# A change to a kernel

A Trainium2 kernel in Tile for eight cores. Each change is traced through the code before it is run; then its result is given, and at the end why.

## The inputs

From the reference program:

~~~python
D_MODEL = 2048
BATCH = 1
SEQ = 512
DEPTH = 1
RW_HEADS = 16
RW_HEAD = 64
RW_DIM = RW_HEADS * RW_HEAD
DECAY_LORA = 96
ICLR_LORA = 96
GATE_LORA = 256
GN_EPS = 64e-5
ATT_HEADS = 16
ATT_KV_HEADS = 4
ATT_GROUP = ATT_HEADS // ATT_KV_HEADS
ATT_HEAD = 64
ATT_Q_DIM = ATT_HEADS * ATT_HEAD
ATT_KV_DIM = ATT_KV_HEADS * ATT_HEAD
WINDOW = 128
BLOCK = 128
D_FF = 5632
CONV_W = 3
RMS_EPS = 1e-6
NEG_BIG = -1e30
RW_SHIFT_COLS = 3 * RW_DIM + DECAY_LORA + ICLR_LORA + GATE_LORA
ATT_COLS = ATT_Q_DIM + 2 * ATT_KV_DIM
GATE_COLS = 2 * D_MODEL
IN_COLS = RW_SHIFT_COLS + ATT_COLS + GATE_COLS
kernel_name = "hybrid_rwkv7_swa_gated_convffn"
_drawn_inputs = setup_float32
def setup_float32(seed: int = 0) -> dict:
    key = jax.random.key(0)
    ks = jax.random.split(key, 26)
    f32 = jnp.float32
    L = DEPTH
    nrm = lambda k, shape, s: jax.random.normal(k, shape, f32) * s
    return {
        "x": nrm(ks[0], (BATCH, SEQ, D_MODEL), 1.0),
        "norm1_g": 1.0 + nrm(ks[1], (L, D_MODEL), 0.02),
        "w_in": nrm(ks[2], (L, D_MODEL, IN_COLS), D_MODEL ** -0.5),
        "rw_mu": jax.random.uniform(ks[3], (L, RW_SHIFT_COLS), f32),
        "rw_w0": jax.random.uniform(ks[4], (L, RW_DIM), f32, -6.0, -1.0),
        "rw_w2": nrm(ks[5], (L, DECAY_LORA, RW_DIM), 0.1 * DECAY_LORA ** -0.5),
        "rw_a0": nrm(ks[6], (L, RW_DIM), 0.5),
        "rw_a2": nrm(ks[7], (L, ICLR_LORA, RW_DIM), ICLR_LORA ** -0.5),
        "rw_g2": nrm(ks[8], (L, GATE_LORA, RW_DIM), GATE_LORA ** -0.5),
        "rw_k_k": 0.85 + nrm(ks[9], (L, RW_DIM), 0.02),
        "rw_k_a": 1.0 + nrm(ks[10], (L, RW_DIM), 0.02),
        "rw_r_k": nrm(ks[11], (L, RW_HEADS, RW_HEAD), 0.1),
        "rw_gn_w": 1.0 + nrm(ks[12], (L, RW_DIM), 0.02),
        "rw_gn_b": nrm(ks[13], (L, RW_DIM), 0.02),
        "q_norm_g": 1.0 + nrm(ks[14], (L, ATT_HEAD), 0.02),
        "k_norm_g": 1.0 + nrm(ks[15], (L, ATT_HEAD), 0.02),
        "attn_sinks": nrm(ks[16], (L, ATT_HEADS), 0.5),
        "w_branch": nrm(ks[17], (L, RW_DIM + ATT_Q_DIM, D_MODEL), RW_DIM ** -0.5),
        "w_out": nrm(ks[18], (L, D_MODEL, D_MODEL), D_MODEL ** -0.5),
        "norm2_g": 1.0 + nrm(ks[19], (L, D_MODEL), 0.02),
        "w_up": nrm(ks[20], (L, D_MODEL, 2 * D_FF), D_MODEL ** -0.5),
        "conv_w": nrm(ks[21], (L, CONV_W, 2 * D_FF), CONV_W ** -0.5),
        "conv_b": nrm(ks[22], (L, 2 * D_FF), 0.02),
        "w_down": nrm(ks[23], (L, D_FF, D_MODEL), D_FF ** -0.5),
    }
def setup_float32(seed=0):
    import zlib
    import numpy as np
    out = dict(_drawn_inputs(seed))
    spreads = {}
    factors = {'norm1_g': 4.031,
     'rw_w2': 64.0,
     'rw_k_k': 200.0,
     'rw_k_a': 8.0,
     'rw_gn_w': 200.0,
     'rw_gn_b': 200.0,
     'q_norm_g': 200.0,
     'k_norm_g': 200.0,
     'attn_sinks': 31.4,
     'norm2_g': 32.272,
     'conv_b': 32.296}
    for name, (base, spread) in spreads.items():
        noise = np.random.default_rng([zlib.crc32(name.encode()), seed]).standard_normal(out[name].shape)
        drawn = base * np.exp(spread * noise) if base else spread * noise
        out[name] = __import__('jax').numpy.asarray(drawn.astype(out[name].dtype))
    for name, factor in factors.items():
        out[name] = (out[name] * factor).astype(out[name].dtype)
    return out
def setup_inputs():
    return {k: jnp.asarray(v).astype(jnp.bfloat16) for k, v in setup_float32(0).items()}
~~~

## The kernel

This version passes the check below.

~~~python
import math
import numpy as np
import ml_dtypes
import concourse.bass as bass
from concourse import mybir
BF = mybir.dt.bfloat16
F32 = mybir.dt.float32
ALU = mybir.AluOpType
ACT = mybir.ActivationFunctionType
AX = mybir.AxisListType
G8 = [list(range(8))]
CORES = ("core_a", "core_b", "hbm")
NEG = -1e30
T = 512
HT = 256
LN_C = -0.5 * math.exp(-0.5)
def input_shard_spec():
    last2 = (None, CORES)
    last3 = (None, None, CORES)
    mid3 = (None, CORES, None)
    return {
        "w_branch": last3, "w_out": last3, "w_down": last3,
        "rw_w0": last2, "rw_a0": last2, "rw_k_k": last2, "rw_k_a": last2,
        "rw_gn_w": last2, "rw_gn_b": last2, "rw_r_k": mid3,
        "rw_w2": last3, "rw_a2": last3, "rw_g2": last3,
        "attn_sinks": last2, "norm2_g": last2,
    }
def _consts():
    p = np.arange(128)
    same = (p[:, None] // 64) == (p[None, :] // 64)
    eye = np.eye(128)
    strict_t = (same & (p[:, None] < p[None, :])).astype(float)
    incl_t = (same & (p[:, None] <= p[None, :])).astype(float)
    strict = strict_t.T
    blk = same.astype(float)
    t64 = lambda m: m[:, 0:64] + m[:, 64:128]
    cb = np.concatenate(
        [eye, t64(strict_t), t64(incl_t), t64(strict_t), t64(incl_t), t64(strict), t64(eye), blk, eye - blk / 64.0,
         np.ones((128, 128)), blk[:, [0, 64]]],
        axis=1,
    ).astype(ml_dtypes.bfloat16)
    d = (128 + p[:, None] - np.arange(256)[None, :]).astype(np.float32)
    ok = (d >= 0) & (d < 128)
    slopes = np.exp2(-8.0 * np.arange(1, 17, dtype=np.float32) / 16).astype(np.float32)
    al = np.where(ok[None], -slopes[:, None, None] * d[None], np.float32(NEG)).astype(np.float32)
    al = al.reshape(8, 2, 128, 256).transpose(0, 2, 1, 3).reshape(8 * 128, 512).copy()
    return cb, al, eye.astype(np.float32)
def kernel(tc, ins, outs):
    nc = tc.nc
    V, S, P, TE, SY = nc.vector, nc.scalar, nc.gpsimd, nc.tensor, nc.sync
    pid = SY.partition_id()
    kvh = pid // 2
    cb_np, al_np, eye_np = _consts()
    cb_d = nc.inline_tensor(cb_np, name="constbf")
    al_d = nc.inline_tensor(al_np, name="alibi")
    ey_d = nc.inline_tensor(eye_np, name="eyef")
    win = ins["w_in"][0].rearrange("(k p) c -> p k c", p=128)
    wup = ins["w_up"][0].rearrange("(k p) c -> p k c", p=128)
    with (
        tc.sbuf_pool(name="keep", bufs=1) as kp,
        tc.psum_pool(name="mm", bufs=2) as pmm,
        tc.psum_pool(name="rw", bufs=4) as prw,
        tc.psum_pool(name="at", bufs=2) as pat,
        tc.manual_schedule(engines={mybir.EngineType.SP}),
    ):
        bp_cm = tc.sbuf_pool(name="big", bufs=1)
        bp = bp_cm.__enter__()
        def big(shape, dt, name, kb):
            return bp.tile(list(shape), dt, name=name, tag=name, offset=int(kb * 1024))
        def mmt(shape=(128, 512), dt=F32):
            return pmm.tile(list(shape), dt, tag="mm", name="mmps")
        def rwt(shape=(128, 512), dt=F32):
            return prw.tile(list(shape), dt, tag="rw", name="rwps")
        def att_t(shape=(128, 512), dt=F32):
            return pat.tile(list(shape), dt, tag="at", name="atps")
        cb = kp.tile([128, 898], BF, name="cb")
        ident_t = kp.tile([128, 128], BF, name="ident")
        ident = ident_t[:]
        mask4 = cb[:, 128:384].rearrange("p (a t) -> p a t", t=64)
        masklow, eyec, blk, center, ones, hsel = (
            cb[:, 384:448], cb[:, 448:512], cb[:, 512:640], cb[:, 640:768], cb[:, 768:896], cb[:, 896:898])
        eyef = kp.tile([128, 128], F32, name="eyef")
        vg = kp.tile([16, 128], BF, name="vg")
        va = kp.tile([16, 128], BF, name="va")
        vm = kp.tile([4, 128], BF, name="vm")
        V.memset(vm[:], 0.0)
        xs = big([128, 4, 2048], BF, "xs", 48)
        xr = ins["x"][0].rearrange("(t p) d -> p t d", p=128)
        w_l = big([128, 16, 56], BF, "w_l", 88)
        w_r = big([128, 16, 128], BF, "w_r", 94)
        w_k = big([128, 16, 128], BF, "w_k", 90)
        w_v = big([128, 16, 128], BF, "w_v", 98)
        w_q = big([128, 16, 128], BF, "w_q", 80)
        w_kv = big([128, 16, 128], BF, "w_kv", 84)
        lw2 = kp.tile([56, 2, 128], BF, name="lw2")
        la2 = kp.tile([56, 3, 128], BF, name="la2")
        lg2 = kp.tile([56, 5, 128], BF, name="lg2")
        V.memset(la2[:], 0.0)
        V.memset(lg2[:], 0.0)
        w2, a2, g2 = ins["rw_w2"][0], ins["rw_a2"][0], ins["rw_g2"][0]
        alb = kp.tile([128, 2, 256], F32, name="alb")
        snk = kp.tile([128, 2], BF, name="snk")
        xo = kp.tile([128, 4, 256], BF, name="xo")
        vb = kp.tile([44, 128], BF, name="vb")
        w_b = big([128, 16, 256], BF, "w_b", 24)
        w_o = big([128, 16, 256], BF, "w_o", 32)
        w_u0 = big([128, 8, 2, 704], BF, "w_u0", 114)
        tiny = [lambda o=o, i=i: SY.dma_start(out=o, in_=i) for o, i in [
            (lw2[:, 0, :], w2[0:56, :]), (lw2[0:40, 1, :], w2[56:96, :]),
            (va[0:1, :], ins["rw_w0"][:, :]), (va[1:2, :], ins["rw_a0"][:, :]),
            (va[2:3, :], ins["rw_k_k"][:, :]), (va[3:4, :], ins["rw_k_a"][:, :]),
            (la2[40:56, 0, :], a2[0:16, :]), (la2[:, 1, :], a2[16:72, :]), (la2[0:24, 2, :], a2[72:96, :]),
            (va[4:5, :], ins["rw_gn_w"][:, :]), (va[5:6, :], ins["rw_gn_b"][:, :]),
            (va[6:7, :], ins["rw_r_k"].rearrange("a h d -> a (h d)")),
            (va[7:9, :], ins["norm2_g"][0].rearrange("(k p) -> k p", p=128)),
            (va[9:10, 0:64], ins["q_norm_g"][:, :]), (va[9:10, 64:128], ins["q_norm_g"][:, :]),
            (va[10:11, 0:64], ins["k_norm_g"][:, :]), (va[10:11, 64:128], ins["k_norm_g"][:, :]),
            (lg2[24:56, 0, :], g2[0:32, :]), (lg2[:, 1:5, :], g2[32:256, :].rearrange("(j p) c -> p j c", p=56)),
        ]]
        def some(n):
            for _ in range(n):
                tiny.pop(0)()
        SY.dma_start(out=ident, in_=cb_d[:, 0:128])
        SY.dma_start(out=vg[:], in_=ins["norm1_g"][0].rearrange("(k p) -> k p", p=128))
        for c in range(2):
            for t in range(2):
                SY.dma_start(out=xs[:, t, c * 1024:c * 1024 + 1024], in_=xr[:, t, c * 1024:c * 1024 + 1024])
        SY.dma_start(out=vm[0:3, :],
                     in_=ins["rw_mu"][0, 0:3072].rearrange("(j c) -> j c", c=1024)[:, bass.ds(pid * 128, 128)])
        SY.dma_start(out=vm[3:4, 0:56], in_=ins["rw_mu"][:, bass.ds(pid * 56 + 3072, 56)])
        SY.dma_start(out=w_l[:], in_=win[:, :, bass.ds(pid * 56 + 3072, 56)])
        SY.dma_start(out=eyef[:], in_=ey_d[:, :])
        SY.dma_start(out=w_k[:], in_=win[:, :, bass.ds(pid * 128 + 1024, 128)])
        some(2)
        SY.dma_start(out=w_r[:], in_=win[:, :, bass.ds(pid * 128, 128)])
        some(2)
        SY.dma_start(out=w_v[:], in_=win[:, :, bass.ds(pid * 128 + 2048, 128)])
        some(2)
        SY.dma_start(out=cb[:, 128:], in_=cb_d[:, 128:])
        SY.dma_start(out=xs[:, 2, :], in_=xr[:, 2, :])
        some(2)
        SY.dma_start(out=xs[:, 3, :], in_=xr[:, 3, :])
        some(5)
        SY.dma_start(out=w_q[:], in_=win[:, :, bass.ds(pid * 128 + 3520, 128)])
        some(3)
        SY.dma_start(out=w_kv[:, :, 0:64], in_=win[:, :, bass.ds(kvh * 64 + 4544, 64)])
        some(3)
        SY.dma_start(out=w_kv[:, :, 64:128], in_=win[:, :, bass.ds(kvh * 64 + 4800, 64)])
        SY.dma_start(out=alb[:].rearrange("p a b -> p (a b)"), in_=al_d[bass.ds(pid * 128, 128), :])
        SY.dma_start(out=snk[:], in_=ins["attn_sinks"][0:1, :].broadcast_to([128, 2]))
        SY.dma_start(out=xo[:], in_=xr[:, :, bass.ds(pid * 256, 256)])
        cw, cbi = ins["conv_w"][0], ins["conv_b"][0]
        bulk = []
        def load(out, in_):
            d = SY.dma_start(out=out, in_=in_)
            if len(bulk) >= 3:
                tc.add_manual_dep(d.ins, bulk[-3].ins.name,
                                  mybir.DependencyInfo(mybir.DependencyClass.Sync, mybir.DependencyReason.DATA))
            bulk.append(d)
        def late_loads():
            for w, n in ((w_b, "w_branch"), (w_o, "w_out")):
                for q in range(2):
                    load(w[:, 8 * q:8 * q + 8, :], ins[n][0].rearrange("(k p) c -> p k c", p=128)[:, 8 * q:8 * q + 8, :])
            for q in range(4):
                for g in range(2):
                    load(w_u0[:, 2 * q:2 * q + 2, g, :], wup[:, 2 * q:2 * q + 2, bass.ds(pid * 704 + g * 5632, 704)])
            for j in range(3):
                for g in range(2):
                    SY.dma_start(out=vb[j * 10 + g * 5:j * 10 + g * 5 + 5, :],
                                 in_=cw[j, bass.ds(pid * 704 + g * 5632, 640)].rearrange("(m c) -> m c", c=128))
                    SY.dma_start(out=vb[40 + j:41 + j, g * 64:g * 64 + 64],
                                 in_=cw[j:j + 1, bass.ds(pid * 704 + g * 5632 + 640, 64)])
            for g in range(2):
                SY.dma_start(out=vb[30 + g * 5:35 + g * 5, :],
                             in_=cbi[bass.ds(pid * 704 + g * 5632, 640)].rearrange("(m c) -> m c", c=128))
                SY.dma_start(out=vb[43:44, g * 64:g * 64 + 64],
                             in_=ins["conv_b"][:, bass.ds(pid * 704 + g * 5632 + 640, 64)])
        vcol = kp.tile([128, 32], F32, name="vcol")
        vgp = att_t((128, 16), BF)
        TE.transpose(vgp[:], vg[:], ident[0:16, 0:16])
        V.tensor_copy(vcol[:, 0:16], vgp[:])
        g1 = lambda k: vcol[:, k:k + 1]
        rmask = kp.tile([128, HT], F32, name="rmask")
        P.memset(rmask[:], 1.0)
        P.memset(rmask[:].rearrange("p (c t) -> p c t", t=64)[:, :, 0:1], 0.0)
        hT = big([128, 16, T], BF, "hT", 64)
        rstd = kp.tile([128, T], F32, name="rstd")
        ssq = kp.tile([128, 4], F32, name="ssq")
        junk = big([128, 2048], BF, "junk", 106)
        mhalf = kp.tile([128, 8], F32, name="mhalf")
        V.memset(mhalf[:], -0.5)
        half = kp.tile([128, 1], F32, name="half")
        V.memset(half[:], 0.5)
        lnc = kp.tile([128, 1], F32, name="lnc")
        V.memset(lnc[:], LN_C)
        def rsq_bcast(src, n, scale, add, name, alloc=rwt):
            s = kp.tile([128, 8], F32, name="rsq", tag="rsq" + name, bufs=1)
            sv = s[:, 0:2 * n]
            V.tensor_scalar(sv, src, scale, add, op0=ALU.mult, op1=ALU.add)
            P.tensor_tensor(sv, sv, mhalf[:, 0:2 * n], op=ALU.pow)
            X = kp.tile([128, (n + 1) // 2, 2, 128], F32, name="rsx", tag="rsx" + name[0], bufs=1)
            w = 128 // min(n, 2)
            for i in range(0, n, 2):
                c = min(n, 2)
                V.tensor_copy(X[:, i // 2].rearrange("p j (d t) -> p j d t", t=w),
                              sv.rearrange("p (j n) -> p j n", n=n)[:, :, i:i + c].unsqueeze(3).to_broadcast([128, 2, c, w]))
            outp = []
            for i in range(0, n, 2):
                ps = alloc((128, 2, 128))
                for j in range(2):
                    TE.transpose(ps[:, j, :], X[:, i // 2, j, :], eyef[:])
                outp.append(ps[:].rearrange("p j t -> p (j t)"))
            return outp
        def xprep(h):
            for k4 in range(4):
                ps = att_t((128, 4, HT), BF)
                for kk in range(4):
                    for j in range(2):
                        TE.transpose(ps[:, kk, j * 128:(j + 1) * 128],
                                     xs[:, 2 * h + j, (4 * k4 + kk) * 128:(4 * k4 + kk + 1) * 128], ident)
                d = hT[:, 4 * k4:4 * k4 + 4, h * HT:(h + 1) * HT]
                if k4 % 2 == 0:
                    V.tensor_tensor(d, ps[:], vcol[:, 4 * k4:4 * k4 + 4].unsqueeze(2).to_broadcast([128, 4, HT]), op=ALU.mult)
                else:
                    for kk in range(4):
                        k = 4 * k4 + kk
                        S.activation(d[:, kk, :], ps[:, kk, :], ACT.Copy, scale=g1(k))
            for j in range(2):
                t = 2 * h + j
                S.activation(junk[:], xs[:, t, :], ACT.Square, accum_out=ssq[:, t:t + 1])
            (ps,) = rsq_bcast(ssq[:, 2 * h:2 * h + 2], 1, 1.0 / 2048, 1e-6, "x", att_t)
            S.copy(rstd[:, h * HT:(h + 1) * HT], ps)
        xprep(0)
        mu_r, mu_k, mu_v, _, w0, a0, k_k, k_a, gn_w, gn_b, r_k = [vcol[:, 16 + i:17 + i] for i in range(11)]
        mu_l = vcol[0:56, 19:20]
        n2g = lambda a: vcol[:, 27 + a:28 + a]
        kgain = vcol[:, 30:31]
        vx = kp.tile([128, 12], F32, name="vx")
        om_r, om_k, om_v, om_l = vx[:, 0:1], vx[:, 1:2], vx[:, 2:3], vx[0:56, 3:4]
        w0h, a0h, omka, qgain = vx[:, 4:5], vx[:, 5:6], vx[:, 6:7], vx[:, 7:8]
        vps = att_t((128, 4), BF)
        TE.transpose(vps[:], vm[:], ident[0:4, 0:4])
        V.tensor_copy(vcol[:, 16:20], vps[:])
        V.tensor_scalar(vx[:, 0:4], vcol[:, 16:20], -1.0, 1.0, op0=ALU.mult, op1=ALU.add)
        def vectors():
            vps = att_t((128, 11), BF)
            TE.transpose(vps[:], va[0:11, :], ident[0:11, 0:11])
            V.tensor_copy(vcol[:, 20:31], vps[:])
            V.tensor_scalar(vx[:, 4:6], vcol[:, 20:22], 0.5, None, op0=ALU.mult)
            V.tensor_scalar(vx[:, 6:7], k_a, -1.0, 1.0, op0=ALU.mult, op1=ALU.add)
            V.tensor_scalar(vx[:, 7:8], vcol[:, 29:30], 0.125, None, op0=ALU.mult)
        def zmm(w, h, m=128, off=0):
            ps = mmt((128, HT))
            for k in range(16):
                TE.matmul(ps[0:m, :], w[:, k, off:off + m], hT[:, k, h * HT:(h + 1) * HT], start=k == 0, stop=k == 15)
            return ps
        zlast = kp.tile([128, 5], F32, name="zlast")
        V.memset(zlast[:], 0.0)
        hs = lambda h: slice(h * HT, (h + 1) * HT)
        zshift = {n: [kp.tile([128, HT], F32 if n == "k" else BF, name=f"zs_{n}{h}") for h in range(2)] for n in "rkvl"}
        def zrw(n, w, h, mu, om, m=128):
            ps = zmm(w, h, m)
            z = kp.tile([128, 1 + HT], F32, name="zb", tag="zb", bufs=2)
            i = "rkvl".index(n)
            V.tensor_copy(z[0:m, 0:1], zlast[0:m, i if h else 4:(i if h else 4) + 1])
            V.tensor_tensor(z[0:m, 1:1 + HT], ps[0:m, :], rstd[0:m, hs(h)], op=ALU.mult)
            t = kp.tile([128, HT], F32, name="zt", tag="zt", bufs=2)
            S.activation(t[0:m, :], z[0:m, 1:1 + HT], ACT.Copy, scale=om)
            V.scalar_tensor_tensor(zshift[n][h][0:m, :], z[0:m, 0:HT], mu, t[0:m, :], op0=ALU.mult, op1=ALU.add)
            if not h:
                V.tensor_copy(zlast[0:m, i:i + 1], z[0:m, HT:HT + 1])
            return zshift[n][h]
        def gather(out, src, pat, stream):
            with tc.collective(replica_groups=G8, shared_outs=[out], sems=1, stream=stream) as cc:
                (recv,) = cc.sems
                inc = cc.remote_dma_broadcast_einops(out, src, remote_sem=recv, repeat=pat)
                cc.wait_inc(recv, inc, acquire=[out])
        lall = [big([56, 8, HT], BF, f"lall{h}", 4 * h) for h in range(2)]
        zr, zk, zv = {}, {}, {}
        def zstage(h):
            if h:
                xprep(h)
            zl = zrw("l", w_l, h, mu_l, om_l, 56)
            gather(lall[h][:], zl[0:56, :], "R p f -> S p R f", "l")
            zk[h] = zrw("k", w_k, h, mu_k, om_k)
            zr[h] = zrw("r", w_r, h, mu_r, om_r)
            zv[h] = zrw("v", w_v, h, mu_v, om_v)
        zstage(0)
        vectors()
        rp_cm = tc.sbuf_pool(name="rwkv", bufs=1)
        rp = rp_cm.__enter__()
        pb = kp.tile([128, 8, 65], F32, name="pb")
        V.memset(pb[:, :, 0:1], 1.0)
        MQ = kp.tile([128, 8, 2, 128], BF, name="MQ")
        P.memset(MQ[:], 0.0)
        Hs = [None] + [kp.tile([128, 128], BF, name=f"H{c}", tag="H", bufs=3) for c in range(1, 9)]
        omine = [kp.tile([128, 2, HT], BF, name=f"omine{h}") for h in range(2)]
        orw = [big([128, 8, HT], BF, f"orw{h}", 4 * h) for h in range(2)]
        oat = [big([128, 8, HT], BF, f"oat{h}", 8 + 4 * h) for h in range(2)]
        def rf(name, dt=F32, shape=(128, HT), bufs=1):
            return rp.tile(list(shape), dt, name=name, tag=name, bufs=bufs)
        def c4(ap):
            return ap.rearrange("p (c t) -> p c t", t=64)
        gcol = kp.tile([128, 1], F32, name="gcol")
        gcp = rwt((128, 1))
        for i in range(5):
            TE.matmul(gcp[:], lg2[:, i, :], ones[0:56, 0:1], start=i == 0, stop=i == 4)
        V.tensor_scalar(gcol[:], gcp[:], 0.5, None, op0=ALU.mult)
        def rwkv(h):
            la = lall[h]
            th = rf("th", BF, (56, 2, HT))
            S.activation(th[:], la[:, 0:2, :], ACT.Tanh)
            sg = big([56, 5, HT], BF, f"sg{h}", 44)
            S.activation(sg[:], la[:, 3:8, :], ACT.Tanh, scale=0.5)
            wa = rwt((128, 2, HT))
            TE.matmul(wa[:, 0, :], lw2[:, 0, :], th[:, 0, :], start=True, stop=False)
            TE.matmul(wa[:, 0, :], lw2[0:40, 1, :], th[0:40, 1, :], start=False, stop=True)
            TE.matmul(wa[:, 1, :], la2[:, 0, :], la[:, 1, :], start=True, stop=False)
            TE.matmul(wa[:, 1, :], la2[:, 1, :], la[:, 2, :], start=False, stop=False)
            TE.matmul(wa[:, 1, :], la2[0:24, 2, :], la[0:24, 3, :], start=False, stop=True)
            tw = rf("kb")
            S.activation(tw[:], wa[:, 0, :], ACT.Tanh, scale=0.5, bias=w0h)
            ta = rf("rn")
            S.activation(ta[:], wa[:, 1, :], ACT.Tanh, scale=0.5, bias=a0h)
            lw = rf("lw")
            S.activation(lw[:], tw[:], ACT.Identity, scale=LN_C, bias=lnc[:, 0:1])
            a = rf("a")
            S.activation(a[:], ta[:], ACT.Identity, scale=0.5, bias=half[:, 0:1])
            L = rf("L")
            V.tensor_tensor_scan(L[:], rmask[:], lw[:], 0.0, op0=ALU.mult, op1=ALU.add)
            pbh = pb[:, 4 * h:4 * h + 4, :]
            S.activation(pbh[:, :, 1:65], c4(L[:]), ACT.Exp)
            eN = rf("eN")
            S.activation(eN[:], L[:], ACT.Exp, scale=-1.0)
            Pc, Pp, Pt = pbh[:, :, 64:65], pbh[:, :, 0:64], pbh[:, :, 1:65]
            k, r, v = zk[h], zr[h], zv[h]
            sq = rf("sq", BF)
            S.activation(sq[:], k[:], ACT.Square, scale=k_k)
            ss = rwt((128, 2, 2))
            for j in range(2):
                TE.matmul(ss[:, j, :], sq[:, j * 128:(j + 1) * 128], hsel, start=True, stop=True)
            sm4 = rf("sm4", F32, (128, 4))
            V.tensor_scalar(sm4[:], ss[:].rearrange("p j d -> p (j d)"), 1e-24, None, op0=ALU.max)
            (rn,) = rsq_bcast(sm4[:], 2, 1.0, 0.0, "k")
            kkn = rf("kkn")
            V.scalar_tensor_tensor(kkn[:], k[:], k_k, rn, op0=ALU.mult, op1=ALU.mult)
            AR = big([128, 2, HT], BF, f"AR{h}", 46.5)
            V.scalar_tensor_tensor(c4(AR[:, 0, :]), c4(kkn[:]), -1.0, Pp, op0=ALU.mult, op1=ALU.mult)
            V.tensor_tensor(c4(AR[:, 1, :]), c4(r[:]), Pt, op=ALU.mult)
            kb = rf("kb")
            V.tensor_tensor(kb[:], kkn[:], a[:], op=ALU.mult)
            BK = big([128, 2, HT], F32, f"BK{h}", 108)
            V.tensor_tensor(BK[:, 0, :], kb[:], eN[:], op=ALU.mult)
            af = rf("lw")
            V.tensor_scalar(af[:], a[:], k_a, omka, op0=ALU.mult, op1=ALU.add)
            kp_ = rf("L")
            V.tensor_tensor(kp_[:], k[:], af[:], op=ALU.mult)
            V.tensor_tensor(BK[:, 1, :], kp_[:], eN[:], op=ALU.mult)
            BKb = big([128, 2, HT], BF, f"BKb{h}", 140)
            S.copy(BKb[:], BK[:])
            TMc = rf("TMc", BF, (128, 2, HT))
            for i in range(2):
                V.tensor_tensor(c4(TMc[:, i, :]), c4(BK[:, i, :]), Pc.to_broadcast([128, 4, 64]), op=ALU.mult)
            rk = rf("rk", BF)
            V.scalar_tensor_tensor(rk[:], r[:], r_k, kp_[:], op0=ALU.mult, op1=ALU.mult)
            bps = rwt((128, HT))
            TE.matmul(bps[:], blk, rk[:], start=True, stop=True)
            bon = rf("bon")
            V.tensor_tensor(bon[:], bps[:], v[:], op=ALU.mult)
            V.tensor_scalar(bon[:], bon[:], gn_b, None, op0=ALU.add)
            gps = rwt((128, HT))
            for i in range(5):
                m = slice(0, 56)
                TE.matmul(gps[:], lg2[m, i, :], sg[m, i, :], start=i == 0, stop=i == 4)
            gt = rf("gt", BF)
            S.activation(gt[:], gps[:], ACT.Identity, scale=0.5, bias=gcol[:])
            tmp = rwt((128, 2, 4, 128), BF)
            for j in range(2):
                TE.transpose(tmp[:, j, 0, :], AR[:, 0, j * 128:(j + 1) * 128], ident)
                for i in range(3):
                    src = TMc[:, i, :] if i < 2 else v[:]
                    TE.transpose(tmp[:, j, 1 + i, :], src[:, j * 128:(j + 1) * 128], ident)
            TM = big([128, 2, 4, 128], BF, f"TM{h}", 106)
            S.copy(TM[:], tmp[:])
            units = [(2 * j + hd, j, hd, c) for j in range(2) for hd in range(2) for c in range(2)]
            sl = lambda i: slice(i * 64, i * 64 + 64)
            tok = lambda j, c: slice(j * 128 + c * 64, j * 128 + c * 64 + 64)
            AT = big([128, 4, 4, 64], BF, f"AT{h}", 136)
            N = [rf("N", BF, (128, 4, 64), bufs=2)] + [None] * 5
            Nt = [None] * 5
            for hd in range(2):
                ps = rwt((128, 2, 4, 64))
                nps = rwt((128, 2, 64))
                for u, j, hh, c in units:
                    if hh != hd:
                        continue
                    ts = tok(j, c)
                    ar = AR[sl(hd), :, ts]
                    TE.matmul(ps[sl(c), j, 0:2, :], BKb[sl(hd), 0, ts], ar, start=True, stop=True)
                    TE.matmul(ps[sl(c), j, 2:4, :], BKb[sl(hd), 1, ts], ar, start=True, stop=True)
                    TE.matmul(nps[sl(c), j, :], AR[sl(hd), 0, ts], BKb[sl(hd), 0, ts], start=True, stop=True)
                V.tensor_tensor(AT[:, hd::2, :, :], ps[:], mask4.unsqueeze(1).to_broadcast([128, 2, 4, 64]), op=ALU.mult)
                V.tensor_tensor(N[0][:, hd::2, :], nps[:], masklow.unsqueeze(1).to_broadcast([128, 2, 64]), op=ALU.mult)
            Nt[0] = AT[:, :, 0, :]
            St = rf("S", BF, (128, 4, 64), bufs=2)
            V.tensor_tensor(St[:], Nt[0], eyec.unsqueeze(1).to_broadcast([128, 4, 64]), op=ALU.add)
            for lv in range(1, 6):
                p1 = rwt((128, 4, 64))
                for u, j, hd, c in units:
                    TE.matmul(p1[sl(c), u, :], Nt[lv - 1][sl(c), u, :], N[lv - 1][sl(c), u, :], start=True, stop=True)
                N[lv] = rf("N", BF, (128, 4, 64), bufs=2)
                S.copy(N[lv][:], p1[:])
                if lv < 5:
                    p2 = rwt((128, 4, 64))
                    for u, j, hd, c in units:
                        TE.matmul(p2[sl(c), u, :], N[lv - 1][sl(c), u, :], Nt[lv - 1][sl(c), u, :], start=True, stop=True)
                    Nt[lv] = rf("Nt", BF, (128, 4, 64), bufs=2)
                    V.tensor_copy(Nt[lv][:], p2[:])
                p3 = rwt((128, 4, 64))
                for u, j, hd, c in units:
                    TE.matmul(p3[sl(c), u, :], N[lv][sl(c), u, :], St[sl(c), u, :], start=True, stop=True)
                S2 = rf("S", BF, (128, 4, 64), bufs=2)
                V.tensor_tensor(S2[:], p3[:], St[:], op=ALU.add)
                St = S2
            akv_ps = rwt((128, 4, 64))
            for u, j, hd, c in units:
                TE.matmul(akv_ps[sl(c), u, :], AT[sl(c), u, 2, :], TM[sl(c), j, 3, sl(hd)], start=True, stop=True)
            akv = rf("akv", BF, (128, 4, 64))
            S.copy(akv[:], akv_ps[:])
            wz_ps = rwt((128, 4, 2, 64))
            for u, j, hd, c in units:
                TE.matmul(wz_ps[sl(c), u, 0, :], St[sl(c), u, :], TM[sl(c), j, 0, sl(hd)], start=True, stop=True)
                TE.matmul(wz_ps[sl(c), u, 1, :], St[sl(c), u, :], akv[sl(c), u, :], start=True, stop=True)
            WZ = rf("WZ", BF, (128, 4, 2, 64))
            S.copy(WZ[:], wz_ps[:])
            for c in range(2):
                rows = slice(c * 64, c * 64 + 64)
                mq = rwt((128, 2, 2, 64))
                for u in range(4):
                    j, hd = u // 2, u % 2
                    o = slice(hd * 64, hd * 64 + 64)
                    TE.matmul(mq[o, j, 0, :], WZ[rows, u, 0, :], TM[rows, j, 1, o], start=True, stop=True)
                    TE.matmul(mq[o, j, 1, :], TM[rows, j, 1, o], WZ[rows, u, 1, :], start=True, stop=False)
                    TE.matmul(mq[o, j, 1, :], TM[rows, j, 2, o], TM[rows, j, 3, o], start=False, stop=True)
                for hd in range(2):
                    o = slice(hd * 64, hd * 64 + 64)
                    dst = MQ[o, 4 * h + c:4 * h + 4:2, :, o]
                    if hd:
                        S.copy(dst, mq[o])
                    else:
                        V.tensor_copy(dst, mq[o])
            Rp = rf("Rp", BF, (128, 2, 128))
            yps = []
            for c in range(2):
                rps = rwt((128, 2, 64))
                for u, j, hd, cc in units:
                    if cc == c:
                        TE.matmul(rps[sl(hd), j, :], WZ[sl(c), u, 0, :], AT[sl(c), u, 1, :], start=True, stop=True)
                V.tensor_tensor(Rp[:, :, sl(c)], rps[:], AR[:, 1, :].rearrange("p (j t) -> p j t", t=128)[:, :, sl(c)], op=ALU.add)
            for c in range(2):
                yps.append(rwt((128, 2, 64)))
                for u, j, hd, cc in units:
                    if cc == c:
                        TE.matmul(yps[c][sl(hd), j, :], WZ[sl(c), u, 1, :], AT[sl(c), u, 1, :], start=j == 0, stop=False, skip_group_check=True)
                        TE.matmul(yps[c][sl(hd), j, :], TM[sl(c), j, 3, sl(hd)], AT[sl(c), u, 3, :], start=False, stop=False, skip_group_check=True)
            for c in range(4):
                g = 4 * h + c
                if g == 0:
                    V.tensor_copy(Hs[1][:], MQ[:, 0, 1, :])
                    continue
                TE.matmul(yps[c % 2][:, c // 2, :], Hs[g][:], Rp[:, c // 2, sl(c % 2)], start=False, stop=c // 2 == 1,
                          skip_group_check=True)
                if g < 7:
                    hp = rwt((128, 128))
                    TE.matmul(hp[:], MQ[:, g, 0, :], Hs[g][:], start=True, stop=True)
                    hq = rf("hq", F32, (128, 128), bufs=2)
                    V.scalar_tensor_tensor(hq[:], Hs[g][:], pb[:, g, 64:65], MQ[:, g, 1, :], op0=ALU.mult, op1=ALU.add)
                    V.tensor_tensor(Hs[g + 1][:], hp[:], hq[:], op=ALU.add)
            yb = rf("sq", BF)
            for c in range(2):
                S.copy(yb[:].rearrange("p (j c t) -> p j c t", j=2, c=2)[:, :, c, :], yps[c][:])
            yd = rwt((128, HT))
            TE.matmul(yd[:], center, yb[:], start=True, stop=True)
            ydf = rf("kb")
            V.tensor_copy(ydf[:], yd[:])
            ysq = rf("rk", BF)
            S.activation(ysq[:], yd[:], ACT.Square)
            yv = rwt((128, 2, 2))
            for j in range(2):
                TE.matmul(yv[:, j, :], ysq[:, j * 128:(j + 1) * 128], hsel, start=True, stop=True)
            (yr,) = rsq_bcast(yv[:].rearrange("p j d -> p (j d)"), 2, 1.0 / 64, 64e-5, "ky")
            yn = rf("kkn")
            V.tensor_tensor(yn[:], ydf[:], yr, op=ALU.mult)
            V.scalar_tensor_tensor(yn[:], yn[:], gn_w, bon[:], op0=ALU.mult, op1=ALU.add)
            V.tensor_tensor(omine[h][:, 0, :], yn[:], gt[:], op=ALU.mult)
            gather(orw[h][:], omine[h][:, 0, :], "R p f -> S p R f", f"o{h}")
        rwkv(0)
        zstage(1)
        w_g = big([128, 16, 512], BF, "w_g", 48)
        for g, base in ((0, 5056), (1, 7104)):
            for q in range(2):
                load(w_g[:, 8 * q:8 * q + 8, g * 256:g * 256 + 256], win[:, 8 * q:8 * q + 8, bass.ds(pid * 256 + base, 256)])
        late_loads()
        kn = big([128, T], BF, "kn", 23)
        vtm = rp.tile([128, 4, 64], BF, name="vtm")
        snkf = rp.tile([128, 2], F32, name="snkf")
        V.tensor_copy(snkf[:], snk[:])
        def att(h):
            ps = zmm(w_q, h)
            qz = big([128, HT], F32, f"qz{h}", 20)
            V.tensor_tensor(qz[:], ps[:], rstd[:, hs(h)], op=ALU.mult)
            ps = zmm(w_kv, h)
            kz = big([128, HT], F32, f"kz{h}", 21)
            V.tensor_tensor(kz[0:64, :], ps[0:64, :], rstd[0:64, hs(h)], op=ALU.mult)
            V.tensor_tensor(kz[64:128, :], ps[0:64, :], rstd[0:64, hs(h)], op=ALU.mult)
            vz = rf("vz", BF, bufs=2)
            V.tensor_tensor(vz[64:128, :], ps[64:128, :], rstd[64:128, hs(h)], op=ALU.mult)
            sqk = big([128, 2, HT], BF, f"sqk{h}", 22)
            S.activation(sqk[:, 0, :], qz[:], ACT.Square)
            S.activation(sqk[:, 1, :], kz[:], ACT.Square)
            ms = att_t((128, 2, 2, 2))
            for j in range(2):
                for b in range(2):
                    TE.matmul(ms[:, j, b, :], sqk[:, b, j * 128:(j + 1) * 128], hsel, start=True, stop=True)
            rqk = rsq_bcast(ms[:].rearrange("p j b d -> p (j b d)"), 4, 1.0 / 64, 1e-6, "q", att_t)
            qn = rf("qn", BF)
            V.scalar_tensor_tensor(qn[:], qz[:], qgain, rqk[0], op0=ALU.mult, op1=ALU.mult)
            V.scalar_tensor_tensor(kn[:, hs(h)], kz[:], kgain, rqk[1], op0=ALU.mult, op1=ALU.mult)
            vp = att_t((128, 2, 64), BF)
            for j in range(2):
                TE.transpose(vp[:, j, :], vz[64:128, j * 128:(j + 1) * 128], ident[64:128, 64:128])
            S.copy(vtm[:, 2 * h:2 * h + 2, :], vp[:])
            sc = big([128, 4, 256], F32, f"sc{h}", 16)
            mx = rf("mx", F32, (128, 4))
            den = rf("den", F32, (128, 4))
            pT = big([128, 4, 2, 128], BF, f"pT{h}", 110)
            pr = big([128, 4, 256], BF, f"pr{h}", 112)
            for u in range(4):
                j, hd = u // 2, u % 2
                n = 2 * h + j
                lo = 0 if n else 128
                rows = slice(hd * 64, hd * 64 + 64)
                ps = att_t((128, 256))
                TE.matmul(ps[:, lo:256], qn[rows, j * 128:(j + 1) * 128], kn[rows, n * 128 - 128 + lo:(n + 1) * 128], start=True, stop=True)
                V.tensor_tensor(sc[:, u, lo:], ps[:, lo:], alb[:, hd, lo:], op=ALU.add)
                V.reduce_max(mx[:, u:u + 1], sc[:, u, lo:], axis=AX.X)
            mxa = rf("mxa", F32, (128, 2, 2))
            V.tensor_tensor(mxa[:], mx[:].rearrange("p (j d) -> p j d", d=2), snkf[:].unsqueeze(1).to_broadcast([128, 2, 2]), op=ALU.max)
            nm = rf("nm", F32, (128, 4))
            V.tensor_scalar(nm[:], mxa[:].rearrange("p j d -> p (j d)"), -1.0, None, op0=ALU.mult)
            es = rf("es", F32, (128, 2, 2))
            V.tensor_tensor(es[:], snkf[:].unsqueeze(1).to_broadcast([128, 2, 2]), mxa[:], op=ALU.subtract)
            S.activation(es[:], es[:], ACT.Exp)
            for u in range(4):
                n = 2 * h + u // 2
                lo = 0 if n else 128
                S.activation(pr[:, u, lo:], sc[:, u, lo:], ACT.Exp, bias=nm[:, u:u + 1], accum_out=den[:, u:u + 1])
            V.tensor_tensor(den[:], den[:], es[:].rearrange("p j d -> p (j d)"), op=ALU.add)
            V.reciprocal(den[:], den[:])
            pT_ps = att_t((128, 4, 2, 128), BF)
            for u in range(4):
                n = 2 * h + u // 2
                lo = 0 if n else 128
                V.tensor_scalar(pr[:, u, lo:], pr[:, u, lo:], den[:, u:u + 1], None, op0=ALU.mult)
                for b in range(2):
                    if n or b:
                        TE.transpose(pT_ps[:, u, b, :], pr[:, u, b * 128:(b + 1) * 128], ident)
            if h:
                S.copy(pT[:], pT_ps[:])
            else:
                S.copy(pT[:, 0:2, 1, :], pT_ps[:, 0:2, 1, :])
                S.copy(pT[:, 2:4], pT_ps[:, 2:4])
            op = att_t((128, 2, 128))
            for u in range(4):
                j, hd = u // 2, u % 2
                n = 2 * h + j
                o = slice(hd * 64, hd * 64 + 64)
                if n:
                    TE.matmul(op[o, j, :], vtm[:, n - 1, :], pT[:, u, 0, :], start=True, stop=False)
                TE.matmul(op[o, j, :], vtm[:, n, :], pT[:, u, 1, :], start=n == 0, stop=True)
            S.copy(omine[h][:, 1, :], op[:].rearrange("p j t -> p (j t)"))
            gather(oat[h][:], omine[h][:, 1, :], "R p f -> S p R f", f"a{h}")
        gts = [big([128, 4, HT], BF, f"gts{h}", 40 + 2 * h) for h in range(2)]
        def gates(h):
            for m in range(4):
                ps = zmm(w_g, h, 128, m * 128)
                gz = kp.tile([128, HT], F32, name="gz", tag="zt", bufs=2)
                V.tensor_tensor(gz[:], ps[:], rstd[:, hs(h)], op=ALU.mult)
                S.activation(gz[:], gz[:], ACT.Tanh, scale=0.5)
                S.activation(gts[h][:, m, :], gz[:], ACT.Identity, scale=0.5, bias=half[:, 0:1])
        ymine = [big([128, 2, HT], BF, f"ymine{h}", 138 if h else 80) for h in range(2)]
        yall = []
        hmine = [big([128, 2, HT], BF, f"hmine{h}", 139 if h else 82) for h in range(2)]
        hall = []
        x1T = [kp.tile([128, 2, HT], BF, name=f"x1T{h}") for h in range(2)]
        rstd2 = [kp.tile([128, HT], F32, name=f"rstd2_{h}") for h in range(2)]
        def branch(h):
            for m in range(2):
                acc = []
                for b, src in ((1, oat[h]), (0, orw[h])):
                    ps = mmt((128, HT))
                    for k in range(8):
                        TE.matmul(ps[:], w_b[:, b * 8 + k, m * 128:(m + 1) * 128], src[:, k, :], start=k == 0, stop=k == 7)
                    t = kp.tile([128, HT], F32, name="bt", tag="bt", bufs=2)
                    V.tensor_tensor(t[:], gts[h][:, 2 * b + m, :], ps[:], op=ALU.mult)
                    acc.append(t)
                V.tensor_tensor(ymine[h][:, m, :], acc[0][:], acc[1][:], op=ALU.add)
            yall.append(big([128, 8, 2, HT], BF, f"yall{h}", 16))
            gather(yall[h][:], ymine[h][:], "R p a f -> S p R a f", f"o{h}")
        def outp(h):
            sqx = kp.tile([128, 2, HT], BF, name="sqx", tag="sqx", bufs=1)
            for m in range(2):
                ps = mmt((128, HT))
                for k in range(16):
                    TE.matmul(ps[:], w_o[:, k, m * 128:(m + 1) * 128], yall[h][:, k // 2, k % 2, :], start=k == 0, stop=k == 15)
                    if k == 0:
                        for j in range(2):
                            TE.matmul(ps[:, j * 128:(j + 1) * 128], xo[:, 2 * h + j, m * 128:(m + 1) * 128], ident,
                                      start=False, stop=False)
                V.tensor_scalar(hmine[h][:, m, :], ps[:], n2g(m), None, op0=ALU.mult)
                S.activation(sqx[:, m, :], ps[:], ACT.Square)
                S.copy(x1T[h][:, m, :], ps[:])
            hall.append(big([128, 8, 2, HT], BF, f"hall{h}", 48 + 8 * h))
            gather(hall[h][:], hmine[h][:], "R p a f -> S p R a f", f"o{h}")
            sp = att_t((128, 2))
            for j in range(2):
                for m in range(2):
                    TE.matmul(sp[:, j:j + 1], sqx[:, m, j * 128:(j + 1) * 128], ones[:, 0:1], start=m == 0, stop=m == 1)
            sm = kp.tile([128, 2], F32, name="sm", tag="sm", bufs=2)
            V.tensor_copy(sm[:], sp[:])
            sall = kp.tile([128, 8, 2], F32, name="sall", tag="sall", bufs=2)
            gather(sall[:], sm[:], "R p f -> S p R f", f"s{h}")
            ssum = kp.tile([128, 2], F32, name="ssum", tag="ssum", bufs=2)
            V.reduce_sum(ssum[:], sall[:].rearrange("p r f -> p f r"), axis=AX.X)
            (ps,) = rsq_bcast(ssum[:], 1, 1.0 / 2048, 1e-6, "x2", att_t)
            S.copy(rstd2[h][:], ps)
        att(0)
        gates(0)
        rwkv(1)
        att(1)
        branch(0)
        gates(1)
        outp(0)
        rp_cm.__exit__(None, None, None)
        w_u1 = big([128, 8, 2, 704], BF, "w_u1", 84)
        for q in range(4):
            for g in range(2):
                load(w_u1[:, 2 * q:2 * q + 2, g, :], wup[:, 8 + 2 * q:10 + 2 * q, bass.ds(pid * 704 + g * 5632, 704)])
        w_uk = lambda k: (w_u0 if k < 8 else w_u1)[:, k % 8]
        w_mix = big([128, 16, 2, 64], BF, "w_mix", 106)
        fp_cm = tc.sbuf_pool(name="ffn", bufs=1, reuse_waits="tile")
        fp = fp_cm.__enter__()
        vcb = fp.tile([128, 44], F32, name="vcb")
        vps2 = rwt((128, 44), BF)
        TE.transpose(vps2[:], vb[:], ident[0:44, 0:44])
        V.tensor_copy(vcb[:], vps2[:])
        def cvec(j, m):
            if m == 10:
                c = 40 + j
            else:
                c = j * 10 + m
            return vcb[:, c:c + 1]
        halo = fp.tile([128, 11, 2], BF, name="halo")
        fmine = [fp.tile([128, 6, HT], BF, name=f"fmine{h}") for h in range(2)]
        fall = [big([128, 8, 5, HT], BF, f"fall{h}", 24 if h else 64) for h in range(2)]
        frem = [big([64, 8, HT], BF, f"frem{h}", 44 if h else 110) for h in range(2)]
        def conv(m, h):
            ps = mmt((128, HT))
            for k in range(16):
                kr, ka = k // 2, k % 2
                rhs = hall[h][:, kr, ka, :]
                if m < 10:
                    TE.matmul(ps[:], w_uk(k)[:, m // 5, (m % 5) * 128:(m % 5 + 1) * 128], rhs, start=k == 0, stop=k == 15)
                else:
                    TE.matmul(ps[:], w_mix[:, k, :, :].rearrange("p g c -> p (g c)"), rhs, start=k == 0, stop=k == 15)
            u = fp.tile([128, 2 + HT], BF, name="u", tag="u", bufs=6)
            if h:
                V.tensor_copy(u[:, 0:2], halo[:, m, :])
            else:
                V.memset(u[:, 0:2], 0.0)
            V.tensor_tensor(u[:, 2:], ps[:], rstd2[h][:], op=ALU.mult)
            if h == 0:
                V.tensor_copy(halo[:, m, :], u[:, HT:])
            c = fp.tile([128, HT], BF, name="cv", tag="cv", bufs=4)
            c2 = fp.tile([128, HT], F32, name="cv2", tag="cv2", bufs=4)
            S.activation(c2[:], u[:, 2:], ACT.Identity, scale=cvec(2, m), bias=cvec(3, m))
            V.scalar_tensor_tensor(c2[:], u[:, 1:1 + HT], cvec(1, m), c2[:], op0=ALU.mult, op1=ALU.add)
            V.scalar_tensor_tensor(c[:], u[:, 0:HT], cvec(0, m), c2[:], op0=ALU.mult, op1=ALU.add)
            return c
        def up(h, hooks):
            for i in range(6):
                if i < 5:
                    cv = conv(i, h)
                    cg = conv(5 + i, h)
                    s = fp.tile([128, HT], BF, name="sl", tag="sl", bufs=2)
                    S.activation(s[:], cg[:], ACT.Silu)
                    V.tensor_tensor(fmine[h][:, i, :], s[:], cv[:], op=ALU.mult)
                else:
                    if h == 0:
                        V.tensor_copy(w_mix[:, 0:8], w_u0[:, :, :, 640:704])
                        V.tensor_copy(w_mix[:, 8:16], w_u1[:, :, :, 640:704])
                    c = conv(10, h)
                    s = fp.tile([128, HT], BF, name="sl", tag="sl", bufs=2)
                    S.activation(s[0:64, :], c[64:128, :], ACT.Silu)
                    V.tensor_tensor(fmine[h][0:64, 5, :], s[0:64, :], c[0:64, :], op=ALU.mult)
                if i == 2:
                    gather(fall[h][:, :, 0:3, :], fmine[h][:, 0:3, :], "R p a f -> S p R a f", f"f{h}")
                if i == 4:
                    gather(fall[h][:, :, 3:5, :], fmine[h][:, 3:5, :], "R p a f -> S p R a f", f"f{h}")
                if i == 5:
                    gather(frem[h][:], fmine[h][0:64, 5, :], "R p f -> S p R f", f"f{h}")
                if i in hooks:
                    hooks[i]()
        up(0, {1: lambda: branch(1), 3: lambda: outp(1)})
        w_d = big([128, 8, 6, 256], BF, "w_d", 0)
        wdr = ins["w_down"][0].rearrange("(r q) c -> q r c", r=8)
        for i in range(5):
            load(w_d[:, :, i, :], wdr[i * 128:(i + 1) * 128])
        load(w_d[0:64, :, 5, :], wdr[640:704])
        up(1, {})
        oall = []
        out = outs[0][0].rearrange("(t p) c -> p t c", p=128)
        def down(h):
            for j in range(2):
                t = 2 * h + j
                ts = slice(j * 128, (j + 1) * 128)
                ps = rwt((128, 256))
                for a in range(2):
                    TE.matmul(ps[:, a * 128:(a + 1) * 128], x1T[h][:, a, ts], ident, start=a == 0, stop=False, skip_group_check=True)
                for i in range(5):
                    for r in range(8):
                        TE.matmul(ps[:], fall[h][:, r, i, ts], w_d[:, r, i, :], start=False, stop=False, skip_group_check=True)
                for r in range(8):
                    TE.matmul(ps[:], frem[h][:, r, ts], w_d[0:64, r, 5, :], start=False, stop=r == 7, skip_group_check=True)
                om = fp.tile([128, 256], BF, name="om", tag="om", bufs=4)
                V.tensor_copy(om[:], ps[:])
                oall.append(big([128, 8, 256], BF, f"oall{t}", 48 + 4 * t))
                gather(oall[t][:], om[:], "R p f -> S p R f", "d")
                SY.dma_start(out=out[:, t, :], in_=oall[t][:].rearrange("p r f -> p (r f)"))
        for h in range(2):
            down(h)
        fp_cm.__exit__(None, None, None)
        bp_cm.__exit__(None, None, None)
~~~

## The check

Each version is built for the chip and then run in the instruction-level simulator with its race detector on. The run must end, and the outputs must be finite and agree with the reference within bounds. A version can fail by a data race, a semaphore race, a deadlock, NaN or inf, wrong values, a read of memory that it has not written, or a refusal by the build. The simulator fills memory that was never written with NaN and refuses most reads of bytes that still belong to an earlier tile. Tile gives a tile its slot at its first write; tiles of one tag take their slots in the order in which the code first writes them, while other ready work may be reordered; a deadlock over slots is found when the kernel is built.

## Change 1, to the kernel above

~~~diff
--- before.py
+++ after.py
@@ -81,7 +81,8 @@
             cb[:, 384:448], cb[:, 448:512], cb[:, 512:640], cb[:, 640:768], cb[:, 768:896], cb[:, 896:898])
         eyef = kp.tile([128, 128], F32, name="eyef")
         vg = kp.tile([16, 128], BF, name="vg")
-        va = kp.tile([16, 128], BF, name="va")
+        va = kp.tile([7, 128], BF, name="va")
+        vn = kp.tile([4, 128], BF, name="vn")
         vm = kp.tile([4, 128], BF, name="vm")
         V.memset(vm[:], 0.0)
         xs = big([128, 4, 2048], BF, "xs", 48)
@@ -112,10 +113,10 @@
             (la2[40:56, 0, :], a2[0:16, :]), (la2[:, 1, :], a2[16:72, :]), (la2[0:24, 2, :], a2[72:96, :]),
             (va[4:5, :], ins["rw_gn_w"][:, :]), (va[5:6, :], ins["rw_gn_b"][:, :]),
             (va[6:7, :], ins["rw_r_k"].rearrange("a h d -> a (h d)")),
-            (va[7:9, :], ins["norm2_g"][0].rearrange("(k p) -> k p", p=128)),
-            (va[9:10, 0:64], ins["q_norm_g"][:, :]), (va[9:10, 64:128], ins["q_norm_g"][:, :]),
-            (va[10:11, 0:64], ins["k_norm_g"][:, :]), (va[10:11, 64:128], ins["k_norm_g"][:, :]),
             (lg2[24:56, 0, :], g2[0:32, :]), (lg2[:, 1:5, :], g2[32:256, :].rearrange("(j p) c -> p j c", p=56)),
+            (vn[0:2, :], ins["norm2_g"][0].rearrange("(k p) -> k p", p=128)),
+            (vn[2:3, 0:64], ins["q_norm_g"][:, :]), (vn[2:3, 64:128], ins["q_norm_g"][:, :]),
+            (vn[3:4, 0:64], ins["k_norm_g"][:, :]), (vn[3:4, 64:128], ins["k_norm_g"][:, :]),
         ]]
         def some(n):
             for _ in range(n):
@@ -138,13 +139,13 @@
         some(2)
         SY.dma_start(out=cb[:, 128:], in_=cb_d[:, 128:])
         SY.dma_start(out=xs[:, 2, :], in_=xr[:, 2, :])
-        some(2)
+        some(3)
         SY.dma_start(out=xs[:, 3, :], in_=xr[:, 3, :])
-        some(5)
+        some(4)
         SY.dma_start(out=w_q[:], in_=win[:, :, bass.ds(pid * 128 + 3520, 128)])
         some(3)
         SY.dma_start(out=w_kv[:, :, 0:64], in_=win[:, :, bass.ds(kvh * 64 + 4544, 64)])
-        some(3)
+        some(len(tiny))
         SY.dma_start(out=w_kv[:, :, 64:128], in_=win[:, :, bass.ds(kvh * 64 + 4800, 64)])
         SY.dma_start(out=alb[:].rearrange("p a b -> p (a b)"), in_=al_d[bass.ds(pid * 128, 128), :])
         SY.dma_start(out=snk[:], in_=ins["attn_sinks"][0:1, :].broadcast_to([128, 2]))
@@ -185,7 +186,8 @@
         P.memset(rmask[:].rearrange("p (c t) -> p c t", t=64)[:, :, 0:1], 0.0)
         hT = big([128, 16, T], BF, "hT", 64)
         rstd = kp.tile([128, T], F32, name="rstd")
-        ssq = kp.tile([128, 4], F32, name="ssq")
+        ssq = kp.tile([128, 4, 2], F32, name="ssq")
+        ssm = kp.tile([128, 4], F32, name="ssm")
         junk = big([128, 2048], BF, "junk", 106)
         mhalf = kp.tile([128, 8], F32, name="mhalf")
         V.memset(mhalf[:], -0.5)
@@ -227,8 +229,11 @@
                         S.activation(d[:, kk, :], ps[:, kk, :], ACT.Copy, scale=g1(k))
             for j in range(2):
                 t = 2 * h + j
-                S.activation(junk[:], xs[:, t, :], ACT.Square, accum_out=ssq[:, t:t + 1])
-            (ps,) = rsq_bcast(ssq[:, 2 * h:2 * h + 2], 1, 1.0 / 2048, 1e-6, "x", att_t)
+                for c in range(2):
+                    S.activation(junk[:, c * 1024:c * 1024 + 1024], xs[:, t, c * 1024:c * 1024 + 1024], ACT.Square,
+                                 accum_out=ssq[:, t, c:c + 1])
+            V.tensor_tensor(ssm[:, 2 * h:2 * h + 2], ssq[:, 2 * h:2 * h + 2, 0], ssq[:, 2 * h:2 * h + 2, 1], op=ALU.add)
+            (ps,) = rsq_bcast(ssm[:, 2 * h:2 * h + 2], 1, 1.0 / 2048, 1e-6, "x", att_t)
             S.copy(rstd[:, h * HT:(h + 1) * HT], ps)
         xprep(0)
         mu_r, mu_k, mu_v, _, w0, a0, k_k, k_a, gn_w, gn_b, r_k = [vcol[:, 16 + i:17 + i] for i in range(11)]
@@ -243,11 +248,15 @@
         V.tensor_copy(vcol[:, 16:20], vps[:])
         V.tensor_scalar(vx[:, 0:4], vcol[:, 16:20], -1.0, 1.0, op0=ALU.mult, op1=ALU.add)
         def vectors():
-            vps = att_t((128, 11), BF)
-            TE.transpose(vps[:], va[0:11, :], ident[0:11, 0:11])
-            V.tensor_copy(vcol[:, 20:31], vps[:])
+            vps = att_t((128, 7), BF)
+            TE.transpose(vps[:], va[0:7, :], ident[0:7, 0:7])
+            V.tensor_copy(vcol[:, 20:27], vps[:])
             V.tensor_scalar(vx[:, 4:6], vcol[:, 20:22], 0.5, None, op0=ALU.mult)
             V.tensor_scalar(vx[:, 6:7], k_a, -1.0, 1.0, op0=ALU.mult, op1=ALU.add)
+        def vectors2():
+            vps = att_t((128, 4), BF)
+            TE.transpose(vps[:], vn[:], ident[0:4, 0:4])
+            V.tensor_copy(vcol[:, 27:31], vps[:])
             V.tensor_scalar(vx[:, 7:8], vcol[:, 29:30], 0.125, None, op0=ALU.mult)
         def zmm(w, h, m=128, off=0):
             ps = mmt((128, HT))
@@ -634,6 +643,7 @@
             V.reduce_sum(ssum[:], sall[:].rearrange("p r f -> p f r"), axis=AX.X)
             (ps,) = rsq_bcast(ssum[:], 1, 1.0 / 2048, 1e-6, "x2", att_t)
             S.copy(rstd2[h][:], ps)
+        vectors2()
         att(0)
         gates(0)
         rwkv(1)
~~~

### Trace

1. Hunks in order.
 - `va` shrinks from 16 to 7 rows, and `vn` [4,128] BF is new in pool `keep`.
 - In `tiny`, the norm2/q_norm/k_norm loads move behind the two `lg2` loads and target `vn` rows 0 to 3.
 - The `some(...)` counts change: 2 to 3, 5 to 4, and the last 3 to `len(tiny)`.
 - `ssq` becomes [128,4,2], and `ssm` [128,4] F32 is new.
 - In `xprep`, each Square is split into two 1024-column halves, a VectorE add is inserted, and `rsq_bcast` reads `ssm`.
 - `vectors()` handles 7 columns (20 to 26). `vectors2()` is new and handles columns 27 to 30 and `vx[:, 7:8]`, through one `at` PSUM tile.
 - `vectors2()` is called between the bulk loads and `att(0)`.

2. Is every `tiny` entry issued exactly once? The new list is lw2 2, w0/a0 2, k_k/k_a 2, la2 3, gn 2, r_k 1, lg2 2, norm2 1, q 2, k 2, which is 19. The pops are 2+2+2+3+4+3 = 16, then `some(len(tiny))`. The argument is evaluated before the loop and equals 3, giving 19. No pop hits an empty list and none is left over.

3. Which entries go where? The third-last group, `some(4)`, issues gn_w, gn_b, r_k and the first lg2 piece. `some(3)` issues the second lg2 piece, norm2 and the first q half. The last three are q half two and both k halves. The `lg2` DMAs now start a little earlier. They write over `V.memset(lg2[:], 0.0)`, which precedes them in the code and needs no input, so Tile orders memset before DMA and SP cannot stall on anything later.

4. Are all bytes of `va` and `vn` written before being read? `va` rows 0 to 6 receive w0, a0, k_k, k_a, gn_w, gn_b and r_k, each a full 128-column row (1024 columns over 8 cores; r_k is 2 heads of 64). `TE.transpose(vps[:], va[0:7, :], ident[0:7, 0:7])` reads exactly those.
 `vn` row 0:2 takes the 256-column norm2 shard as [2,128]; row 2 takes q twice, in columns 0:64 and 64:128; row 3 takes k likewise. `vn[:]` is fully written, so no NaN row enters the transpose, where a NaN would spread through the identity product.

5. Do the columns match the names? The name list starts at 16: w0=20, a0=21, k_k=22, k_a=23, gn_w=24, gn_b=25, r_k=26. `vcol[:, 20:27]` covers those seven. The second copy fills 27 to 30: `n2g(0)`=27, `n2g(1)`=28, the q gain at 29 feeding `vx[:, 7:8]`, and `kgain`=30. This equals the former row order 7 to 10.

6. Could a reader come before `vectors2()`? `rwkv(0)` uses k_k, k_a, `omka`, `w0h`, `a0h`, gn_w, gn_b and r_k, all from `vectors()`, which still writes `vx[:, 4:7]`. `qgain` and `kgain` are first read in `att(0)`, and `n2g` in `outp(0)`; both follow the call in the code. Tile draws the read-after-write edges on `vcol` and `vx`, so reordering cannot overtake them.

7. Is the 7-column BF transpose legal? The Trainium skill's PSUM page says a 2-byte transpose writes pairs, with an odd tail paired with zero. Seven elements at unit step from a bank start put element 6 in a low half and a zero in slot 7. The copy reads only columns 0 to 6, and the tile owns the padded bank. The four-column version has no tail at all. A VectorE read of BF from PSUM into F32 SBUF is allowed for any dtype.

8. The split Square: for h=0, t=0, c=0 writes `ssq[:, 0, 0:1]` and c=1 writes `ssq[:, 0, 1:2]`; t=1 follows. For h=1 it is t=2 and 3, last write `ssq[:, 3, 1:2]`. Each accumulator output is its own F32 [128,1] column, with no column hit twice. The slices 0:1024 and 1024:2048 cover each row once. The `xs` halves for t=0,1 were loaded by separate DMAs, and t=2,3 by whole-row DMAs; each half is covered.

9. The new add: `ssq[:, 2h:2h+2, 0]` and `[..., 1]` are [128,2] with step 2, the output `ssm[:, 2h:2h+2]` is [128,2], all F32 in SBUF from partition 0, so both inputs share a start quadrant. The sum equals the old sum up to fp32 rounding. The add depends on four ScalarE accumulations, which Tile semaphores. `rsq_bcast` then reads two columns with n=1, as `sv = s[:, 0:2]` expects.

10. Does the change create a slot cycle? `junk` at 106 KiB is still written in `xprep(1)`, while `TM0` (106) and `BK0` (108), first written in `rwkv(0)`, need its bytes. So `xprep(1)` must be able to run ahead of those. Its `at` tiles are preceded only by those of `xprep(0)`, the `vm` transpose and `vectors()`. `rwkv(0)` takes only `rw` tiles, and the new add needs nothing of `rwkv(0)`. Had `vectors2()` waited on something late it might matter, but its `at` tile comes after those of `xprep(1)`, needs only `vn` and `ident`, and is freed by one copy before `att(0)`. The `vn` loads sit on SP ahead of the `w_g` load that waits for `xs`. No cycle forms.

11. Space, in bytes per partition. `big` ends at 141 KiB (`BKb` at 140 plus 1 KiB) = 144384. `keep` before: about 43376. `rwkv` pool: about 20072; `ffn` is about 18676 and replaces it. The sum is 207832 against about 212992 usable, leaving about 5160. Growth is `vn` 256 + `ssm` 16 + `ssq` 16 = 288; `va` keeps 256 per partition. Rounding each small tile up costs a few hundred bytes at most, so it fits.

12. Weighing: no fault was found on any schedule. The riskiest new access is the read of `vcol[:, 27:31]` and `vx[:, 7:8]` in `att(0)`, closed by `vectors2()` standing directly before `att(0)` with all of `vn` loaded by `some(len(tiny))`. The forecast is that the version passes.

Verdict before the run: it passes the check (chance of passing: 94 in 100).

### Result

The version passed the check.

## Why change 1 passed

A near version produced NaN or inf:

~~~text
concourse.bass_interp.WorkerFailure: Worker process crashed during simulation: 1 (exit code 1), 2 (exit code 1), 3 (exit code 1), 4 (exit code 1), 5 (exit code 1), 6 (exit code 1), 7 (exit code 1), 8 (exit code 1)
Worker 1 raised bass_rust.NonfiniteError: atps_1025 has 64 nan elements, 12.5%
(The other workers' errors are in this exception's `raised`, and on stderr.)
~~~

From that version to this one:

~~~diff
--- before.py
+++ after.py
@@ -146,5 +146,5 @@
         some(3)
         SY.dma_start(out=w_kv[:, :, 0:64], in_=win[:, :, bass.ds(kvh * 64 + 4544, 64)])
-        some(2)
+        some(len(tiny))
         SY.dma_start(out=w_kv[:, :, 64:128], in_=win[:, :, bass.ds(kvh * 64 + 4800, 64)])
         SY.dma_start(out=alb[:].rearrange("p a b -> p (a b)"), in_=al_d[bass.ds(pid * 128, 128), :])
~~~

The weakest place is the last rows of the new tile `vn`, because moving entries to the end of `tiny` makes the final pop count decide whether they load at all.

`tiny` holds 19 entries. The groups 2, 2, 2, 3, 4, 3 issue 16, and `some(len(tiny))` evaluates 3 before its loop and issues the rest. `vn` is then fully written before `TE.transpose(vps[:], vn[:], ident[0:4, 0:4])`, and `vectors2()` fills `vcol[:, 27:31]` and `vx[:, 7:8]` ahead of `att(0)`.

The near version has `some(2)` there, so 18 are issued. The one left is the last: `vn[3:4, 64:128]` from `k_norm_g`. The simulator fills unwritten memory with NaN. Transposed, that half row is column 3 on partitions 64 to 127. The message's 64 NaN elements at 12.5% mean a 512-element tile, exactly `att_t((128, 4), BF)`; its name prefix `atps` agrees. The message gives no source line, but only two `at` tiles have that shape: the other holds the transpose of `vm`, which `V.memset(vm[:], 0.0)` fills and which the differing line does not touch. So it is the `vectors2()` tile.

The deciding rule is that every BF element whose transposed value is then read must have been written, or that later read meets the NaN: the code gives the count, the message the NaN. What those bytes would hold on a chip is not shown; it was not run there.

The trace in hindsight. Steps 2 and 4 decided it: 16 + 3 = 19 loads, and `vn` covered row by row.

Step 4 is false in "a NaN would spread through the identity product". Spreading would give 4 × 64 = 256 NaN elements; the near run shows 64, one column only.

Step 10 is false in "preceded only by those of `xprep(0)`, the `vm` transpose and `vectors()`": `vgp = att_t((128, 16), BF)` comes first too. It is freed by its copy, so the conclusion stands.

Step 12 is false as worded in "all of `vn` loaded by `some(len(tiny))`": that call issues the last three of the five `vn` loads, and the `some(3)` before it issues norm2 and the first q half, as step 3 says. All five are still issued.

Step 11's totals recount: 144384 + 43376 + 20072 = 207832, leaving 5160, growth 288. Its padding figure was an estimate; the pass settles that the space fits, and also settles the slot-cycle doubt.

To carry over. When DMA loads are kept in a list that is popped in counted groups, recount the pops against the entries after any reordering, and check that every row and column half of the destination tile is loaded before a transpose reads it.
